# A change to a kernel

A Trainium2 kernel in raw Bass. Each change is traced through the code before it is run; then its result is given, and at the end why.

## The inputs

From the reference program:

~~~python
D_MODEL = 1024
BATCH = 1
SEQ = 256
DEPTH = 2
D_MIX = D_MODEL
N_MIXERS = 4
GROUP_W = D_MIX // N_MIXERS
MLA_HEADS = 4
MLA_V = GROUP_W // MLA_HEADS
MLA_NOPE = MLA_V
MLA_ROPE = MLA_NOPE // 2
MLA_Q_RANK = D_MODEL // 4
MLA_KV_RANK = D_MODEL // 8
ROPE_THETA = 10000.0
MAX_START = 4096
CONV_CH = GROUP_W
CONV_K = 3
GMLP_GROUPS = 4
GMLP_CHUNK = 128
NSA_HEADS = 4
NSA_DH = GROUP_W // NSA_HEADS
CMP_LEN = 32
CMP_STRIDE = 16
CMP_HIDDEN = 4 * NSA_DH
SEL_LEN = 64
N_SELECT = 16
WINDOW = 512
Q_BLOCK = 128
FORCE_SCORE = 1e4
D_FF = 7 * D_MODEL // 2
N_EXPERTS = 8
TOP_K = 2
EPS = 1e-6
NEG = -1e30
IN_SIZES = (MLA_Q_RANK, MLA_KV_RANK, MLA_ROPE,
            CONV_CH, CONV_CH, CONV_CH,
            GROUP_W, GROUP_W,
            NSA_HEADS * NSA_DH,
            NSA_DH, NSA_DH, NSA_DH, NSA_DH, NSA_DH, NSA_DH,
            NSA_HEADS * 3)
D_IN = sum(IN_SIZES)
kernel_name = 'hybrid_mla_conv_gmlp_nsa_moe'
~~~

The reference program's inputs, by name, type and shape:

~~~text
x: float32 [1, 256, 1024]
positions: int32 [1, 256]
attn_norm: float32 [2, 1024]
w_in: float32 [2, 1024, 2348]
mla_q_norm: float32 [2, 256]
mla_w_uq: float32 [2, 256, 384]
mla_kv_norm: float32 [2, 128]
mla_w_ukv: float32 [2, 128, 512]
conv_w: float32 [2, 3, 256]
gmlp_ln: float32 [2, 256]
gmlp_w_s: float32 [2, 4, 128, 128]
gmlp_b_s: float32 [2, 4, 128]
nsa_pe_k: float32 [2, 32, 64]
nsa_w1_k: float32 [2, 2048, 256]
nsa_w2_k: float32 [2, 256, 64]
nsa_pe_v: float32 [2, 32, 64]
nsa_w1_v: float32 [2, 2048, 256]
nsa_w2_v: float32 [2, 256, 64]
group_norm: float32 [2, 4, 256]
w_o: float32 [2, 1024, 1024]
ffn_norm: float32 [2, 1024]
dense_w_gate: float32 [1, 1024, 3584]
dense_w_up: float32 [1, 1024, 3584]
dense_w_down: float32 [1, 3584, 1024]
moe_router: float32 [1, 1024, 8]
moe_w_gate: float32 [1, 8, 1024, 3584]
moe_w_up: float32 [1, 8, 1024, 3584]
moe_w_down: float32 [1, 8, 3584, 1024]
final_norm: float32 [1024]
~~~

## The kernel

This version passes the check below. Parts that the changes do not touch are left out, as marked.

~~~python
from contextlib import ExitStack
import concourse.bass as bass
from concourse import mybir
ALU = mybir.AluOpType
ACT = mybir.ActivationFunctionType
F32 = mybir.dt.float32
F32R = mybir.dt.float32r
I32 = mybir.dt.int32
AX_X = mybir.AxisListType.X
P = 128
EPS = 1e-6
NEG = -1e30
TINY = 1.2e-38
NOPE, ROPE, HEADS = 64, 32, 4
QK = NOPE + ROPE
HALF = ROPE // 2
DH = 64
CMP_STRIDE, CMP_LEN = 16, 32
# ... lines 19 to 27 left out
def hybrid_trunk(nc, x, positions, rope_inv, attn_norm, w_in, mla_q_norm, mla_w_uq, mla_kv_norm, mla_w_ukv,
# ... lines 29 to 31 left out
    _, SEQ, D = x.shape
    L = attn_norm.shape[0]
# ... lines 34 to 39 left out
    GW = D // 4
    QR, KVR = mla_q_norm.shape[1], mla_kv_norm.shape[1]
    NC = SEQ // CMP_STRIDE - CMP_LEN // CMP_STRIDE + 1
    CH = nsa_w1_k.shape[2]
    assert NB == 2 and L == 2 and KT == 8 and FF % W == 0 and E == 8
    sizes = [QR, KVR, ROPE, GW, GW, GW, GW, GW, HEADS * DH] + [DH] * 6 + [HEADS * 3]
# ... lines 46 to 113 left out
    with ExitStack() as ctx:
# ... lines 115 to 118 left out
        bank = [ctx.enter_context(nc.psum_tensor(f"bank{i}", [P, W], F32)) for i in range(8)]
# ... lines 120 to 133 left out
        w_ukv = sb("w_ukv", [P, L, HEADS * 2 * DH])
        w2 = sb("w2", [P, L, 2, CH // P, DH])
# ... lines 136 to 141 left out
        conv_u = tsb("conv_u", [P, NB, GW])
# ... lines 143 to 159 left out
        hid_x, hid_z, hid_e = (conv_u[:, 0, i * 64:(i + 1) * 64] for i in range(3))
# ... lines 161 to 164 left out
        behind = tsb("behind", [P, NB * (HEADS + 1) * QK + NB * HEADS * QK + NB * HEADS * DH + 4 * NB * (HEADS + 1) * HALF])
# ... lines 166 to 219 left out
        fold = sb("fold", [P, 16])
        with nc.sbuf_tensor("fetch_2", [P, D], F32) as fetch_2:
            pass
        hidT = sb("hidT", [P, CH // P, 16])
        hidR = sb("hidR", [P, CH // P, HEADS, 32])
        kcT = sb("kcT", [P, 16])
        vcd = sb("vcd", [P, HEADS * DH])
# ... lines 227 to 357 left out
        s_hc = sem("compress_hidden_turned")
        s_hr = sem("compress_hidden_repeated")
        s_kcp = sem("compressed_kv_in_psum")
        s_kc = sem("compressed_kv_ready")
# ... lines 362 to 526 left out
        for l in range(L):
# ... lines 528 to 531 left out
            small(w2[:, l, 0, :, :], nsa_w2_k[l].rearrange("(k p) n -> p k n", p=P))
            small(w2[:, l, 1, :, :], nsa_w2_v[l].rearrange("(k p) n -> p k n", p=P))
# ... lines 534 to 650 left out
        def _(pool):
# ... lines 652 to 657 left out
            for t, v in ((ident, 0.0), (amask, 0.0), (tri, 1.0), (ones, 1.0), (neghalf, -0.5), (hidR, 0.0),
                         (vcd, 0.0), (pc, 0.0), (shift, 0.0), (carry, 0.0), (cmask, 0.0), (cvalid, 1.0),
# ... lines 660 to 728 left out
        def _(pe):
            def mm(o, lhsT, rhs, start, stop):
                return nc.tensor.matmul(o, lhsT, rhs, start=start, stop=stop)
# ... lines 732 to 771 left out
            def conv(l):
# ... lines 773 to 776 left out
                for b in range(NB):
                    o = bank[1][:, b * GW:(b + 1) * GW]
                    mm(o, ident[:, :], conv_k[:, 2, b, :], True, False)
                    for s in (1, 2):
                        last = mm(o, shift[:, s - 1, :], conv_k[:, 2 - s, b, :], False, b == 0 and s == 2)
                    if b:
                        for s in (1, 2):
                            last = mm(o, carry[:, s - 1, :], conv_k[:, 2 - s, b - 1, :], False, s == 2)
                last.then_inc(s_cv, 1)
            def product3(o, xh_, xl_, wh_, wl_, first, last):
                mm(o, xh_, wh_, first, False)
                mm(o, xh_, wl_, False, False)
                return mm(o, xl_, wh_, False, last)
# ... lines 790 to 802 left out
                                    product3(bank[4 + b][:, 0:n], pxh[:, k, b * P:(b + 1) * P],
                                             pxl[:, k, b * P:(b + 1) * P], first[:, 0, k * W:(k + 1) * W],
                                             first[:, 1, k * W:(k + 1) * W], k == 0, False)
                        if j == 0:
                            pe.wait_ge(s_pxl, 4 * l + 2 * hh + 2)
                        pe.wait_ge(s_inl, 2 * NIN * l + p + 1)
                        wh, wl = half_part(in_h, p, n), half_part(in_l, p, n)
                        for b in range(NB):
                            m = NB * j + b
                            if m >= 4 and hh == 0:
                                done = NIN * l + (m - 4) // 2 + 1
                                pe.wait_ge(s_pea if m % 2 == 0 else s_pev, done)
                            for k in range(0 if p else 2, KT // 2):
                                kk_ = KT // 2 * hh + k
                                i = product3(bank[4 + m % 4][:, 0:n], pxh[:, kk_, b * P:(b + 1) * P],
                                             pxl[:, kk_, b * P:(b + 1) * P], wh[:, k, :], wl[:, k, :],
                                             kk_ == 0, kk_ == KT - 1)
                            if hh:
                                i.then_inc(s_pp, 1)
                            elif b == NB - 1:
                                i.then_inc(s_inu, 1)
                        if p == 2 * NIN - 2:
                            raise_latents(l)
                            spatial(l)
            def raise_latents(l):
                pe.wait_ge(s_cT, l + 1)
                pe.wait_ge(s_pev, NIN * l + NIN - 1)
                for b in range(NB):
                    for k in range(QR // P):
                        mm(bank[2 * b][:, 0:HEADS * QK], cT[:, k, b * P:(b + 1) * P], w_uq[:, l, k, :],
                           k == 0, k == QR // P - 1)
                    mm(bank[(3, 7)[b]][:, :], cT[:, 2, b * P:(b + 1) * P], w_ukv[:, l, :],
                       True, True).then_inc(s_qp, 1)
            def spatial(l):
                pe.wait_ge(s_gv, l + 1)
                pe.wait_ge(s_yc, l + 1)
                if l == 0:
                    pe.wait_ge(s_ws, 1)
                sv = bank[1][:, :].rearrange("p (b n) -> p b n", b=NB)
                for g in range(4):
                    c = GW + g * DH
                    i = mm(sv[:, :, g * DH:(g + 1) * DH], wsT[:, l * 4 + g, :], gel[:, :, c:c + DH], True, True)
                i.then_inc(s_sv, 1)
            def turn_mla(l):
                pe.wait_ge(s_rope, l + 1)
                pe.wait_ge(s_qa, l + 1)
                for hd in range(HEADS):
                    for b in range(NB):
                        cs = slice((hd % 2) * SEQ + b * P, (hd % 2) * SEQ + (b + 1) * P)
                        turn(bank[2 * (hd // 2)][0:QK, cs], q5[:, b, hd, :])
                        i = turn(bank[3 + 4 * (hd // 2)][0:QK, cs], kk[:, b, hd, :])
                i.then_inc(s_qTp, 1)
            def turn_blocks(l):
                out_a = NIN * (l + 1)
                pe.wait_ge(s_pea, out_a)
                pe.wait_ge(s_pev, out_a)
                for j, c in enumerate((NKC, NVC)):
                    for odd in range(2):
                        for b in range(NB):
                            i = mm(bank[6][odd * DH:(odd + 1) * DH, j * P + b * DH:j * P + (b + 1) * DH],
                                   proj[:, b, c:c + DH], ident[:, odd::2], True, True)
                i.then_inc(s_zp, 1)
            def turn_nsa(l):
                pe.wait_ge(s_yg, l + 1)
                for j, c in enumerate((NKS, NKW)):
                    for b in range(NB):
                        turn(bank[1][0:DH, j * SEQ + b * P:j * SEQ + (b + 1) * P], proj[:, b, c:c + DH])
                for hd in range(HEADS):
                    for b in range(NB):
                        i = turn(bank[4 + hd // 2][0:DH, (hd % 2) * SEQ + b * P:(hd % 2) * SEQ + (b + 1) * P],
                                 proj[:, b, NQ + hd * DH:NQ + (hd + 1) * DH])
                i.then_inc(s_nTp, 1)
            def compress(l, j):
                if j == 0:
                    pe.wait_ge(s_blk, l + 1)
                q = chunk_mix[l] + NIN + j
                ring_ready(pe, q)
                w = wtile[q % RING].rearrange("p (k n) -> p k n", k=16)
                for k in range(16):
                    c = 32 * (k % 4)
# ... lines 883 to 899 stand in the diff
                i.then_inc(s_kcp, 1)
            def compressed_scores(l, b):
                pe.wait_ge(s_kc, l + 1)
                for hd in range(HEADS):
                    c = (b * HEADS + hd) * 16
                    i = mm(bank[6][:, c:c + NC], nqT[0:DH, hd, b * P:(b + 1) * P], kcT[0:DH, 0:NC], True, True)
                if b == NB - 1:
                    i.then_inc(s_scp, 1)
            def turn_compressed(l):
                pe.wait_ge(s_pc, l + 1)
                for b in range(NB):
                    i = turn(bank[6][:, b * P:(b + 1) * P], pc[:, b, :, :].rearrange("p h c -> p (h c)"))
                i.then_inc(s_pcp, 1)
            def compressed_values(l):
                pe.wait_ge(s_pcT, l + 1)
                for b in range(NB):
                    i = mm(bank[6][:, b * GW:(b + 1) * GW], pcT[:, b, :], vcd[:, :], True, True)
                i.then_inc(s_oc, 1)
            def scores(l, n):
                kind, b, hs = UNITS[n]
                m = l * NU + n
                if n == 0:
                    pe.wait_ge(s_qT, l + 1)
                    pe.wait_ge(s_mr, l + 1)
                elif n == 1:
                    pe.wait_ge(s_nT, l + 1)
                else:
                    pe.wait_ge(s_e, m - 1)
                width = (b + 1) * P
                mask = mask_r[:, 2 - b:3, :].rearrange("p (o b) k -> p o (b k)", o=1)
                mm(bank[n % 2][:, :].rearrange("p (h k) -> p h k", k=width), mask_r[:, 0, :],
                   mask.to_broadcast([P, len(hs), width]), True, False)
                for j, hd in enumerate(hs):
                    c = j * width
                    if kind == 0:
                        q_, k_ = qT[0:QK, hd, b * P:(b + 1) * P], kT[0:QK, hd, 0:width]
                    else:
                        q_, k_ = nqT[0:DH, hd, b * P:(b + 1) * P], nkT[0:DH, kind - 1, 0:width]
                    i = mm(bank[n % 2][:, c:c + width], q_, k_, False, j == len(hs) - 1)
                i.then_inc(s_sp, 1)
            def turn_probs(l, n):
                m = l * NU + n
                pe.wait_ge(s_e, m + 1)
                if n >= 2:
                    pe.wait_ge(s_tc, m - 1)
                for j in range(4):
                    i = turn(bank[2 + n % 2][:, j * P:(j + 1) * P], prob[:, n % 2, j * P:(j + 1) * P])
                i.then_inc(s_tp, 1)
            OUT_BANK = (7, 4, 5)
            def values(l, n):
                kind, b, hs = UNITS[n]
                pe.wait_ge(s_tc, l * NU + n + 1)
                for j, hd in enumerate(hs):
                    o = bank[OUT_BANK[kind]][:, b * GW + hd * DH:b * GW + (hd + 1) * DH]
                    for kb in range(b + 1):
                        v = (vv[:, kb, hd, :] if kind == 0
                             else proj[:, kb, (NVS, NVW)[kind - 1]:(NVS, NVW)[kind - 1] + DH])
                        c = (j * (b + 1) + kb) * P
                        i = mm(o, probT[:, n % 2, c:c + P], v, kb == 0, kb == b)
                i.then_inc(s_ov, 1)
            def attend(l):
                turn_mla(l)
                turn_blocks(l)
                turn_nsa(l)
                scores(l, 0)
                compress(l, 0)
                scores(l, 1)
                for n in range(NU):
                    turn_probs(l, n)
                    if n + 2 < NU:
                        scores(l, n + 2)
                    elif n == NU - 2:
                        output_part(l, 1, 0, (2, 3))
                    else:
                        output_part(l, 1, 0, (4, 5))
# ... lines 975 to 992 stand in the diff
            def turn_group(l, g):
                pe.wait_ge(s_gxs, 3 * l + (2, 1, 1, 3)[g])
                t = 4 * (3 * l + 1)
                if g == 1:
                    pe.wait_ge(s_ym, l + 1)
                elif g == 2:
                    pe.wait_ge(s_xTv, t + 2)
                elif g == 0:
                    pe.wait_ge(s_xTa, t + 2)
                for k in (2 * g, 2 * g + 1):
                    for b in range(NB):
                        i = turn(bank[TURN_BANK[g]][:, (k % 2) * SEQ + b * P:(k % 2) * SEQ + (b + 1) * P],
                                 xs[:, b, k * P:(k + 1) * P])
                i.then_inc(s_xp, 1)
            def output_part(l, b, j, ks):
                t = 4 * (3 * l + 1)
                q = chunk_mix[l] + NIN + 2 + j
                ring_ready(pe, q)
                tile = wtile[q % RING].rearrange("p (k n) -> p k n", k=KT)
                for k in ks:
                    g = k // 2
                    if k % 2 == 0:
                        pe.wait_ge(s_xTv if g % 2 else s_xTa, t + (4, 2, 2, 4)[g])
                    i = mm(bank[WO_BANK[b][j]][:, :], xT[:, k, b * P:(b + 1) * P], tile[:, k, :],
                           k == 2, k == KT - 1)
                return i
            def output(l):
                output_part(l, 0, 1, (2, 3, 4, 5))
                output_part(l, 1, 1, (2, 3, 4, 5))
                pe.wait_ge(s_xTa, 4 * (3 * l + 1) + 4)
                output_part(l, 0, 0, (2, 3, 4, 5, 0, 1))
                output_part(l, 0, 1, (0, 1))
                output_part(l, 1, 0, (0, 1))
                output_part(l, 1, 1, (0, 1))
                turn_group(l, 3)
                for b in range(NB):
                    for j in range(2):
                        output_part(l, b, j, (KT - 2, KT - 1)).then_inc(s_wo, 1)
            def ffn(f, blocks, c=0, g=0):
                def turn_hidden(n):
                    pe.wait_ge(s_hid, c * FS + (n + 1))
                    for b in range(blocks):
                        for k in range(4):
                            last = turn(bank[2 + b if blocks == 2 else 1][:, k * P:(k + 1) * P], hid[:, b, k * P:(k + 1) * P])
                    last.then_inc(s_hT, 1)
                def piece(j):
                    part, n, hh = ORDER[j]
                    pe.wait_ge(s_lo, g * PIECES + (j + 1))
                    wh, wl = part_h[:, j % PARTS, :], part_l[:, j % PARTS, :]
                    if part < 2:
                        if (part, hh) == (0, 0):
                            past(pe, s_sg, c * FS + n)
                        if (part, hh) == (1, 0):
                            past(pe, s_hid, c * FS + n)
                            if blocks == 2:
                                past(pe, s_hTl, c * FS + n)
                        for b in range(blocks):
                            for k in range(4):
                                if blocks == 2 and j < 2 and b == 0 and k % 2 == 0:
                                    pe.wait_ge(s_xl, 2 * j + k // 2 + 1)
                                ks, xs_ = slice(k * W, (k + 1) * W), slice(b * P, (b + 1) * P)
                                last = product3(bank[2 * part + b][:, :], xh[:, 4 * hh + k, xs_],
                                                xl[:, 4 * hh + k, xs_], wh[:, ks], wl[:, ks],
                                                hh == 0 and k == 0, hh == 1 and k == 3)
                    else:
                        if hh == 0:
                            pe.wait_ge(s_hTl, c * FS + (n + 1))
                        for b in range(blocks):
                            for k in range(2):
                                for side in range(2):
                                    ks = slice(k * D + side * W, k * D + (side + 1) * W)
                                    xs_ = slice((2 * hh + k) * P, (2 * hh + k + 1) * P)
                                    last = product3(bank[4 + 2 * b + side][:, :], hTh[:, b, xs_], hTl[:, b, xs_],
                                                    wh[:, ks], wl[:, ks], n == 0 and hh == 0 and k == 0,
                                                    n == FS - 1 and hh == 1 and k == 1)
                    last.then_inc(s_used, 1)
                for j in range(PIECES - 2):
                    piece(j)
                    part, n, hh = ORDER[j]
                    if (part, hh) == (0, 0) and n:
# ... lines 1073 to 1076 left out
            def gather(n):
                pe.wait_ge(s_gm, n + 1)
                for k in range(KT):
                    for b in range(NB):
                        last = mm(bank[6 + k // 4][:, (k % 4) * P:(k % 4 + 1) * P], xs[:, b, k * P:(k + 1) * P],
# ... lines 1082 to 1101 left out
            def warm(count):
                for _ in range(count):
                    mm(bank[7][:, :], part_h[:, 0, 0:P], part_h[:, 0, 0:W], True, True)
# ... lines 1105 to 1107 left out
            for i in range(KT // 2):
                pe.wait_ge(s_xTv if i % 2 else s_xTa, t + 2 * (i // 2 + 1))
                for k in (2 * i, 2 * i + 1):
                    c = 32 * (k % 4)
                    last = mm(bank[0][c:c + 32, 0:SEQ], w_r4[:, k, :], xT[:, k, :],
# ... lines 1113 to 1118 left out
            for b in range(NB):
                last = mm(bank[1][:, b * E:(b + 1) * E], lgT[:, b * P:(b + 1) * P], fold[:, 0:E], True, True)
# ... lines 1121 to 1123 left out
            mm(bank[2][:, 0:2 * E], tri[:, :], rsg[:, 1].rearrange("p b e -> p (b e)"), True, False)
            mm(bank[2][:, E:2 * E], ones[:, :], rsg[:, 1, 0, :], False, True).then_inc(s_rk, 1)
            for b in range(NB):
                last = mm(bank[0][:, 0:E], ones[:, :], rsg[:, 1, b, :], b == 0, b == NB - 1)
            last.then_inc(s_rk, 1)
            warm(1)
            def scatter(m):
                pe.wait_ge(s_ye, m + 1)
                for b in range(NB):
                    for half in range(2):
                        last = mm(bank[6 - 2 * b + half][:, :], ggT[:, b, :], ye[:, half * W:(half + 1) * W],
                                  True, True)
                last.then_inc(s_ysp, 1)
            def gather_expert(e, r):
                if e == 0:
                    if r == 0:
                        pe.wait_ge(s_xs, 1)
                    for k in range(KT // 2):
                        for b in range(NB):
# ... lines 1143 to 1145 left out
                            last = mm(gather_bank(e, r)[:, k * P:(k + 1) * P], xs[:, b, kk_ * P:(kk_ + 1) * P],
# ... lines 1147 to 1153 left out
                if NARROW[e]:
                    for k in range(KT):
                        for b in range(NB):
                            last = mm(gather_bank(e, 0)[:, k * FEW:(k + 1) * FEW], xs[:, b, k * P:(k + 1) * P],
# ... lines 1158 to 1160 left out
                for k in range(KT // 2):
                    for b in range(NB):
                        kk_ = KT // 2 * r + k
                        last = mm(gather_bank(e, r)[:, k * P:(k + 1) * P], xs[:, b, kk_ * P:(kk_ + 1) * P],
# ... lines 1165 to 1171 left out
            def scatter_last(r):
# ... lines 1173 to 1177 left out
                mm(bank[(6, 7, 4, 5)[r]][:, :], ggT[:, b, :], ye[:, half * W:(half + 1) * W], True, True).then_inc(m_ysp, 1)
# ... lines 1179 to 1188 left out
            def narrow_piece(j):
# ... lines 1190 to 1193 left out
                if part < 2:
# ... lines 1195 to 1202 left out
                    for k in range(ks):
                        for t in range(2):
                            kk_, at_ = i * ks + k, k * n + t * wide
                            last = mm(bank[2 * part][t * FEW:(t + 1) * FEW, 0:wide], xn[:, kk_, :],
                                      w[:, at_:at_ + wide], kk_ == 0, kk_ == KT - 1)
                else:
# ... lines 1209 to 1213 left out
                    for k in range(2):
                        for side in range(2):
                            kk_, at_ = 2 * i + k, k * D + side * W
                            t, c = divmod(kk_, wide // P)
                            last = mm(bank[7][side * FEW:(side + 1) * FEW, :],
# ... lines 1219 to 1292 left out
        def _(act):
# ... lines 1294 to 1360 left out
            for l in range(L):
# ... lines 1362 to 1438 left out
                for j in range(2):
                    copy(nqT[0:DH, 2 * j:2 * j + 2, :].rearrange("p h t -> p (h t)"), bank[4 + j][0:DH, :], DH ** -0.5)
                copy(nkT[0:DH, :, :].rearrange("p h t -> p (h t)"), bank[1][0:DH, :]).then_inc(s_nT, 1)
# ... lines 1442 to 1447 left out
                for n, (kind, b, hs) in enumerate(UNITS):
# ... lines 1449 to 1453 left out
                    for j, hd in enumerate(hs):
                        i = nc.scalar.activation(
                            prob[:, n % 2, j * width:(j + 1) * width], bank[n % 2][:, j * width:(j + 1) * width],
                            ACT.Exp, bias=nmax[:, n % 2, j:j + 1],
                            accum_out=psums[:, kind, b * HEADS + hd:b * HEADS + hd + 1])
# ... lines 1459 to 1461 left out
                    if n == 1:
                        act.wait_ge(s_hp, 2 * l + 2)
                        copy(conv_u[:, :, :].rearrange("p b c -> p (b c)"), bank[6][:, :]).then_inc(s_hg, 1)
# ... lines 1465 to 1475 left out
                    if n == 6:
                        act.wait_ge(s_scm, l + 1)
                        nc.scalar.activation(pc[:, :, :, 0:NC].rearrange("p b h c -> p (b h) c"), sc[:, :, 0:NC],
# ... lines 1479 to 1628 left out
        def _(dve):
# ... lines 1630 to 1641 left out
            link(nc.vector.tensor_reduce(fold[:, :], ident[:, :].rearrange("p (c r) -> p r c", c=4)[:, 0:16, :],
# ... lines 1643 to 1682 left out
            for l in range(L):
# ... lines 1684 to 1697 left out
                for j, (c, n) in enumerate(IN_CHUNKS):
# ... lines 1699 to 1713 left out
                    if j == NIN - 3:
# ... lines 1715 to 1723 left out
                        link(tt(conv_u[:, :, :], proj[:, :, CC:CC + GW], proj[:, :, CHV:CHV + GW], ALU.mult))
                        for k in range(3):
                            w = cw_row[:, l:l + 1, k * GW:(k + 1) * GW].to_broadcast([P, NB, GW])
                            i = tt(conv_k[:, k, :, :], conv_u[:, :, :], w, ALU.mult)
# ... lines 1728 to 1742 left out
                    if j == NIN - 2:
# ... lines 1744 to 1747 left out
                        i.then_inc(s_mv, 1)
                        dve.wait_ge(s_grs, l + 1)
                        for b in range(NB):
                            link(ts(gel[:, b, GW:], gel[:, b, GW:], mv[:, b, 0:1], rs[:, 6 + b:7 + b],
                                    ALU.subtract, ALU.mult))
                        tt(gel[:, :, GW:], gel[:, :, GW:], ln_row[:, l:l + 1, :].to_broadcast([P, NB, GW]),
                           ALU.mult).then_inc(s_gv, 1)
                        dve.wait_ge(s_cv, l + 1)
                        tt(y[:, :, GW:2 * GW], bank[1][:, :].rearrange("p (b n) -> p b n", b=NB),
                           proj[:, :, CB:CB + GW], ALU.mult).then_inc(s_yc, 1)
                        dve.wait_ge(s_yc, l + 1)
                        dve.wait_ge(s_qa, l + 1)
                        if l == 0:
                            dve.wait_ge(s_sin, 1)
                        x1, x2 = q5[:, :, :, NOPE:NOPE + HALF], q5[:, :, :, NOPE + HALF:]
                        five = [P, NB, HEADS + 1, HALF]
                        cos_b = cos_t[:, :, None, :].to_broadcast(five)
                        sin_b = sin_t[:, :, None, :].to_broadcast(five)
                        tt(rt[:, 0], x1, cos_b, ALU.mult)
                        tt(rt[:, 1], x2, sin_b, ALU.mult)
                        tt(rt[:, 2], x1, sin_b, ALU.mult)
                        link(tt(rt[:, 3], x2, cos_b, ALU.mult))
                        tt(x1, rt[:, 0], rt[:, 1], ALU.subtract)
                        link(tt(x2, rt[:, 2], rt[:, 3], ALU.add))
                        for b in range(NB):
                            i = nc.vector.tensor_copy(kk[:, b, :, NOPE:],
                                                      q5[:, b, HEADS:HEADS + 1, NOPE:].to_broadcast([P, HEADS, ROPE]))
                        i.then_inc(s_rope, 1)
                        dve.wait_ge(s_sv, l + 1)
                        for g in range(4):
                            i = nc.vector.scalar_tensor_tensor(
                                out=y[:, :, 2 * GW + g * DH:2 * GW + (g + 1) * DH],
                                in0=bank[1][:, :].rearrange("p (b n) -> p b n", b=NB)[:, :, g * DH:(g + 1) * DH],
                                scalar=columns("bs", 4 * l + g), in1=gel[:, :, g * DH:(g + 1) * DH],
                                op0=ALU.add, op1=ALU.mult)
                        i.then_inc(s_yg, 1)
                        dve.wait_ge(s_yg, l + 1)
                dve.wait_ge(s_zp, l + 1)
                nc.vector.memset(blk[:, :, :, NC:, :].rearrange("p j a c r -> p (j a) (c r)"), 0.0)
                for j, name in enumerate(("pe_k", "pe_v")):
                    z = bank[6][:, j * P:(j + 1) * P].rearrange("p (c r) -> p c r", r=8)
                    for a in range(2):
                        c = row_at[name] + 16 * l + 8 * a
                        pe_ = cols[:, None, c:c + 8].to_broadcast([P, NC, 8])
                        i = tt(blk[:, j, a, 0:NC, :], z[:, a:a + NC, :], pe_, ALU.add)
                i.then_inc(s_blk, 1)
                def row_max(n):
                    kind, b, hs = UNITS[n]
                    m = l * NU + n
                    dve.wait_ge(s_sp, m + 1)
                    if n >= 2:
                        dve.wait_ge(s_e, m - 1)
                    nc.vector.tensor_reduce(
                        nmax[:, n % 2, 0:len(hs)],
                        bank[n % 2][:, :].rearrange("p (h k) -> p h k", h=len(hs)), AX_X, ALU.max,
                        negate=True).then_inc(s_mx, 1)
                for n in range(NU):
                    row_max(n)
                    if n == 3:
                        dve.wait_ge(s_hc, l + 1)
                        link(nc.vector.tensor_copy(hid_x, bank[6][:, 0:64]))
                        link(tt(hid_z, hid_x, hid_x, ALU.mult))
                        link(ts(hid_z, hid_z, GELU_CUBE, 1.0, ALU.mult, ALU.add))
                        tt(hid_z, hid_z, hid_x, ALU.mult).then_inc(s_hg, 1)
                    if n == 4:
                        dve.wait_ge(s_ov, l * NU + 3)
                        link(nc.vector.reciprocal(prec[:, 0, :], psums[:, 0, :]))
                        for b in range(NB):
                            i = tt(y[:, b, 0:GW].rearrange("p (h d) -> p h d", d=DH),
                                   bank[7][:, b * GW:(b + 1) * GW].rearrange("p (h d) -> p h d", d=DH),
                                   prec[:, 0, b * HEADS:(b + 1) * HEADS, None].to_broadcast([P, HEADS, DH]),
                                   ALU.mult)
                        i.then_inc(s_ym, 1)
                        dve.wait_ge(s_ym, l + 1)
                        dve.wait_ge(s_hr, 2 * l + 1)
                        link(ts(hid_e, hid_e, 1.0, None, ALU.add))
                        link(nc.vector.reciprocal(hid_e, hid_e))
                        x_, e_ = (v.rearrange("p (j t c) -> p j t c", j=2, t=2)[:, :, :, 0:NC] for v in (hid_x, hid_e))
                        tt(hidT[:, :, 0:NC], x_[:, 0], e_[:, 0], ALU.mult)
                        spread_ = [P, 2, HEADS, NC]
# ... lines 1828 to 1839 stand in the diff
                        scale_group(2).then_inc(s_gxs, 1)
                        dve.wait_ge(s_gex, l + 1)
                        link(ts(gexp[:, :, :], gexp[:, :, :], 1.0, None, ALU.add))
# ... lines 1843 to 1848 stand in the diff
                                    cmask[:, b:b + 1, 0:NC].to_broadcast([P, HEADS, NC]), ALU.add))
                        link(nc.vector.tensor_reduce(scm[:, :], sc[:, :, 0:NC], AX_X, ALU.max))
                        tt(sc[:, :, 0:NC], sc[:, :, 0:NC], scm[:, :, None].to_broadcast([P, NB * HEADS, NC]),
                           ALU.subtract).then_inc(s_scm, 1)
                    if n == 7:
                        group_out(l, 1, 7)
                        dve.wait_ge(s_pc, l + 1)
                        link(nc.vector.tensor_reduce(pcs[:, :], pc[:, :, :, 0:NC].rearrange("p b h c -> p (b h) c"),
                                                     AX_X, ALU.add))
                        dve.wait_ge(s_pcp, l + 1)
                        nc.vector.tensor_copy(pcT[:, :, :].rearrange("p b t -> p (b t)"),
                                              bank[6][:, 0:NB * P]).then_inc(s_pcT, 1)
                        link(nc.vector.reciprocal(pcs[:, :], pcs[:, :]))
                        link(tt(pcs[:, :].rearrange("p (b h) -> p b h", b=NB),
                                pcs[:, :].rearrange("p (b h) -> p b h", b=NB),
                                cvalid[:, :, None].to_broadcast([P, NB, HEADS]), ALU.mult))
                    if n == 8:
                        dve.wait_ge(s_gsc, 3 * l + 2)
                        scale_group(0).then_inc(s_gxs, 1)
                dve.wait_ge(s_ov, l * NU + NU)
                link(nc.vector.reciprocal(prec[:, 1:, :], psums[:, 1:, :]))
                full = [P, NB * HEADS, DH]
                def spread(ap):
                    return ap[:, :, None].to_broadcast(full)
                def heads(ap):
                    return ap.rearrange("p (h d) -> p h d", d=DH)
                gate3 = gsig[:, :, :].rearrange("p b (h k) -> p (b h) k", k=3)
                tt(coef[:, 0, :], pcs[:, :], gate3[:, :, 0], ALU.mult)
                tt(coef[:, 1, :], prec[:, 1, :], gate3[:, :, 1], ALU.mult)
                link(tt(coef[:, 2, :], prec[:, 2, :], gate3[:, :, 2], ALU.mult))
                dve.wait_ge(s_oc, l + 1)
                t0 = nsa_t[:, 0].rearrange("p b (h d) -> p (b h) d", d=DH)
                t1 = nsa_t[:, 1].rearrange("p b (h d) -> p (b h) d", d=DH)
                tt(t0, heads(bank[6][:, :]), spread(coef[:, 0, :]), ALU.mult)
                link(tt(t1, heads(bank[4][:, :]), spread(coef[:, 1, :]), ALU.mult))
                link(tt(t0, t0, t1, ALU.add))
                link(tt(t1, heads(bank[5][:, :]), spread(coef[:, 2, :]), ALU.mult))
                tt(y[:, :, 3 * GW:], nsa_t[:, 0], nsa_t[:, 1], ALU.add).then_inc(s_y, 1)
                dve.wait_ge(s_gsc, 3 * l + 3)
                scale_group(3).then_inc(s_gxs, 1)
                for j in AHEAD[0]:
                    if l:
                        split_moe(j)
                    else:
                        split(l, j)
                group_out(l, 3, 3)
                for b in range(NB):
                    for j in range(2):
                        dve.wait_ge(s_wo, 4 * l + 2 * b + j + 1)
                        tt(h[:, b, j * W:(j + 1) * W], h[:, b, j * W:(j + 1) * W],
                           bank[WO_BANK[b][j]][:, :], ALU.add).then_inc(s_hb, 1)
                dve.wait_ge(s_hb, 4 * (l + 1))
                dve.sem_inc(s_h, 1)
                dve.sem_inc(s_y, 1)
                if l:
                    turned(3 * l + 2)
                else:
                    for k in range(KT):
                        if k % 2 == 0:
                            dve.wait_ge(s_xh, k // 2 + 1)
                        i = nc.vector.scalar_tensor_tensor(
                            out=xl[:, k, :], in0=bank[FFN_BANK[k // 2]][:, (k % 2) * SEQ:(k % 2 + 1) * SEQ],
                            scalar=columns("ffn", k), in1=xh[:, k, :].bitcast(F32),
                            op0=ALU.mult, op1=ALU.subtract)
                        i.then_inc(s_xl if k % 2 else s_xTv, 1)
                    def ffn(f, blocks, c=0, g=0):
                        def product(n):
                            dve.wait_ge(s_sg, c * FS + (n + 1))
                            dve.wait_ge(s_used, f * PIECES + (AT[1, n, 1] + 1))
                            past(dve, s_hT, c * FS + n)
                            for b in range(blocks):
                                if blocks == 2:
                                    i = nc.vector.scalar_tensor_tensor(
                                        out=hid[:, b, :], in0=bank[2 + b][:, :], scalar=rs[:, b:b + 1],
                                        in1=sg[:, b, :], op0=ALU.mult, op1=ALU.mult)
                                else:
                                    i = tt(hid[:, b, :], bank[2 + b][:, :], sg[:, b, :], ALU.mult)
                            i.then_inc(s_hid, 1)
                        def turned_out(n):
                            dve.wait_ge(s_hTh, c * FS + (n + 1))
# ... lines 1929 to 2180 left out
~~~

## The check

Each version is built for the chip and then run in the instruction-level simulator with its race detector on. The run must end, and the outputs must be finite and agree with the reference within bounds. A version can fail by a data race, a semaphore race, a deadlock, NaN or inf, wrong values, a read of memory that it has not written, or a refusal by the build. The simulator fills memory that was never written with NaN and refuses most reads of bytes that still belong to an earlier tile.

## Change 1, to the kernel above

~~~diff
--- before.py
+++ after.py
@@ -883,17 +883,20 @@
                     i = mm(bank[6][c:c + 32, j * CH:(j + 1) * CH], blk[:, j, k // 8, :, k % 8], w[:, k, :],
                            k < 4, k >= 12)
                 i.then_inc(s_hp, 1)
-            def turn_hidden_blocks(l):
+            def turn_hidden_blocks(l, j):
                 pe.wait_ge(s_hg, 2 * l + 1)
-                for j in range(2):
-                    for t in range(CH // P):
-                        i = mm(bank[6][:, j * 32 + t * 16:j * 32 + (t + 1) * 16],
-                               conv_u[:, j, t * P:(t + 1) * P], fold[:, :], True, True)
-                i.then_inc(s_hc, 1)
-            def compressed_rows(l):
+                for t in range(CH // P):
+                    i = mm(bank[6][:, j * 32 + t * 16:j * 32 + (t + 1) * 16],
+                           conv_u[:, j, t * P:(t + 1) * P], fold[:, :], True, True)
+                if j:
+                    i.then_inc(s_hc, 1)
+            def compressed_keys(l):
                 pe.wait_ge(s_hr, 2 * l + 2)
                 for t in range(CH // P):
-                    mm(bank[6][0:DH, 128:128 + NC], w2[:, l, 0, t, :], hidT[:, t, 0:NC], t == 0, t == CH // P - 1)
+                    i = mm(bank[6][0:DH, 128:128 + NC], w2[:, l, 0, t, :], hidT[:, t, 0:NC], t == 0, t == CH // P - 1)
+                i.then_inc(s_kcp, 1)
+            def compressed_rows(l):
+                pe.wait_ge(s_kc, l + 1)
                 for t in range(CH // P):
                     i = mm(bank[6][:, 192:192 + DH], hidR[:, t, :, :].rearrange("p h c -> p (h c)"),
                            w2[:, l, 1, t, :], t == 0, t == CH // P - 1)
@@ -975,18 +978,19 @@
                     values(l, n)
                     if n == 0:
                         compress(l, 1)
-                    if n == 1:
-                        turn_hidden_blocks(l)
+                    if n in (1, 2):
+                        turn_hidden_blocks(l, n - 1)
                     if n == 3:
+                        compressed_keys(l)
+                    if n == 4:
                         compressed_rows(l)
-                    if n == 4:
                         compressed_scores(l, 0)
                     if n == 5:
                         turn_group(l, 1)
                         compressed_scores(l, 1)
                     if n == 6:
+                        turn_group(l, 2)
                         turn_compressed(l)
-                        turn_group(l, 2)
                     if n == 7:
                         compressed_values(l)
                         turn_group(l, 0)
@@ -1828,12 +1832,8 @@
                         tt(hidR[:, :, :, 0:NC], x_[:, 1, :, None, :].to_broadcast(spread_),
                            e_[:, 1, :, None, :].to_broadcast(spread_), ALU.mult).then_inc(s_hr, 1)
                     if n == 5:
-                        dve.wait_ge(s_kcp, l + 1)
-                        nc.vector.tensor_copy(kcT[0:DH, 0:NC], bank[6][0:DH, 128:128 + NC])
-                        for hd in range(HEADS):
-                            i = nc.vector.tensor_copy(vcd[32 * hd:32 * hd + 32, hd * DH:(hd + 1) * DH],
-                                                      bank[6][32 * hd:32 * hd + 32, 192:192 + DH])
-                        i.then_inc(s_kc, 1)
+                        dve.wait_ge(s_kcp, 2 * l + 1)
+                        nc.vector.tensor_copy(kcT[0:DH, 0:NC], bank[6][0:DH, 128:128 + NC]).then_inc(s_kc, 1)
                         dve.wait_ge(s_gsc, 3 * l + 1)
                         dve.wait_ge(s_xp, XB * (3 * l + 1))
                         scale_group(1)
@@ -1843,6 +1843,9 @@
                         link(nc.vector.reciprocal(gsig[:, :, :], gexp[:, :, :]))
                     if n == 6:
                         dve.wait_ge(s_scp, l + 1)
+                        for hd in range(HEADS):
+                            nc.vector.tensor_copy(vcd[32 * hd:32 * hd + 32, hd * DH:(hd + 1) * DH],
+                                                  bank[6][32 * hd:32 * hd + 32, 192:192 + DH])
                         for b in range(NB):
                             link(tt(sc[:, b * HEADS:(b + 1) * HEADS, :][:, :, 0:NC],
                                     bank[6][:, b * 64:(b + 1) * 64].rearrange("p (h c) -> p h c", c=16)[:, :, 0:NC],
~~~

### Trace

1. Hunks.
- PE: `turn_hidden_blocks` takes `j`. Each call writes bank 6 columns 32j to 32j+31, and only j=1 raises `s_hc`.
- PE: `compressed_keys` (bank 6 columns 128:143) is split off and raises `s_kcp`. `compressed_rows` (columns 192:256) now waits for `s_kc` and raises `s_kcp` again.
- `attend`: hidden turns at n=1 and n=2, keys at n=3, rows and scores 0 at n=4, and `turn_group(l, 2)` before `turn_compressed` at n=6.
- DVE n=5: wait becomes `2 * l + 1`; only kcT is copied, and that copy raises `s_kc`.
- DVE n=6: the four vcd copies now follow the `s_scp` wait.

2. Sizes. NC = 256/16 - 2 + 1 = 15. `compress` fills bank 6 with two CH-wide pieces that ACT copies whole into conv_u (2 x 256), so CH = 256 and CH//P = 2. A block of width 128 fits four heads and one of width 256 fits two. That gives three units per kind and NU = 9, which agrees with `if n == 8`.

3. Hidden turns. Both calls wait for `s_hg` 2l+1, which ACT's `copy(conv_u...)` raises at n=1. That copy ends the only read of bank 6 at that time. j=0 writes columns 0:32 and j=1 writes 32:64, each matmul with start and stop true, so no sum is left open for a later start to spoil. DVE reads `bank[6][:, 0:64]` after `s_hc` l+1. The Trainium skill's TensorE page states that matmuls start and complete in program order, so the increment on the last j=1 matmul covers j=0.

4. Does DVE overwrite conv_u while the later j=1 call reads it? hid_x, hid_z and hid_e lie in `conv_u[:, 0, 0:192]`, and j=1 reads `conv_u[:, 1, ...]`. DVE writes them only after `dve.wait_ge(s_hc, l + 1)` in any case. Closed twice over.

5. `s_hc` now comes after PE's values(2), which needs `s_tc` 3 (l=0), and DVE waits for it at n=3 before row_max(4). The printed DVE loop raises no `s_tc`, so the probT copies are elsewhere, presumably on ACT. Can that copy depend on row_max(4)? At ACT n=1, `act.wait_ge(s_hp, 2 * l + 2)` needs compress(1), which follows values(0) and hence copy 0. So copy 0 comes before that block. Likewise DVE waits for `s_scp` at n=6, before row_max(7). PE raises it after values(5), so copy 5 cannot follow exp(7). Copy n therefore sits no later than ACT iteration n+1, before its special blocks, if the loop is regular. Copy 2 then needs exp(3), hence row_max(3), and DVE has issued that before its n=3 block. It needs scores(3), issued at PE n=1. No cycle appears there.

6. One ACT block is left out: the one that computes hid_e after `s_hg` 2l+2 and raises `s_hr` 2l+1. A place at ACT n=2 would now block copy 2, while n=3 or n=4 after the copy would not. The printed lines do not place it. DVE consumes it at n=4 and its input is made at DVE n=3, so nothing printed points to n=2.

7. Keys. PE n=3 waits for `s_hr` 2l+2, raised by DVE n=4 on the hidR write after hidT. DVE n=4 needs `s_ov` l*NU+3, raised by values(2), already issued. scores(5) also comes before the keys, so row_max(5) is free. The keys write partitions 0:64 over two matmuls, start then stop, and raise `s_kcp`. The hidden columns were read before `s_hg` 2l+2.

8. `s_kcp` counts: l=0 gives 1 (keys) and 2 (rows); l=1 gives 3 and 4. DVE waits for 1, then 3. Rows cannot issue before `s_kc`, which follows that DVE wait, so the rows increment cannot meet the keys wait. At l=1, value 3 can only be the keys. All increments come from PE in order.

9. Rows against the kcT copy: does PE write bank 6 while DVE reads it? Between keys and rows PE issues turn_probs(4) in bank 2, scores(6) in bank 0 and values(4) in bank 4 or 5. `pe.wait_ge(s_kc, l + 1)` holds the rows until the copy completes. DVE raises `s_kc` before its n=5 waits on `s_gsc` and `s_xp`, so the PE wait depends only on row_max(5) and the keys. It is satisfiable.

10. Rows drop their own `s_hr` wait. PE already passed it in `compressed_keys` on the same queue, so hidR is ready. The first row matmul has start true and the second accumulates, with nothing between.

11. compressed_scores now follow the rows while vcd is not yet copied. They write columns 0:63 at b=0 and 64:127 at b=1; the rows stay at 192:256. Their start flags clear written bits in the bank but not data, as the Trainium skill's PSUM page says. The row sum is already closed, so its data stays. The scores read kcT, guarded by `s_kc`.

12. vcd copies at DVE n=6. `s_scp` is raised by the last score matmul, later than the rows in PE order, so the rows have landed. Does PE use bank 6 meanwhile? After scores 1, PE reaches scores(8) in bank 0, values(6) and turn_group(2). The next bank 6 write is `turn_compressed`, columns 0:256, which overwrites the row columns. It waits for `s_pc`, raised by ACT after `s_scm`, which DVE raises after the vcd copies. VectorE is strict FIFO on the same page, and linked operations follow those copies before `s_scm`. The overwrite is ordered.

13. vcd's reader, `compressed_values`, waits for `s_pcT`, raised at DVE n=7 after these copies. The off-diagonal zeros are still Pool's memset. Copy operands are unchanged, at partition starts 0, 32, 64 and 96. For l=1, overwriting vcd follows l=0's `s_oc` wait.

14. The swap at n=6: `turn_group(l, 2)` waits for `s_gxs` 3l+1 (DVE n=5) and `s_xTv` t+2. The latter matches `group_out(l, 1, 7)`, whose body is left out, at the top of DVE n=7. That stands before `dve.wait_ge(s_pc...)` and `dve.wait_ge(s_pcp...)`. Reaching it needs row_max(7), from scores(7) issued at PE n=5, and turn_group(1), also at n=5. Neither needs `turn_compressed`, so PE proceeds, turns group 2 and then raises `s_pcp`. The `s_xp` order of groups 1, 2, 0, 3 is unchanged. TURN_BANK is left out; the `s_ym`, `s_xTv` and `s_xTa` guards fit reuse of bank 7, and they travel with the call.

15. Storage: hidT, hidR, kcT and vcd overlie fetch_2's former bytes. vcd's final read in compressed_values is unmoved, and it is later on PE than the moved hidR read. The fetch's guard is not printed, but one covering that vcd read also covers hidR.

16. Weighing. No printed access lost its order. The riskiest new access is the delayed vcd read of bank 6 columns 192:256; the `s_scp` wait closes it before and the `s_scm` to `s_pc` chain closes it after. The remaining doubt is a hang from the unseen ACT hid_e block. The expected result is a pass.

Verdict before the run: it passes the check (chance of passing: 87 in 100).

### Result

The version passed the check. It also gave the right result on a Trainium2 chip.

## Why change 1 passed

A near version failed with a data race:

~~~text
PsumBankConflict: PSUM bank conflict (core 0): PE WRITE(bank6) and the earlier DVE READ(bank6) both use PSUM bank 6, partitions 0-31, and nothing orders them: the earlier instruction is DVE instruction #98 and engine PE is only synchronized with DVE instructions through #97.
Prior Instruction I-11584 : DVE TensorCopy wait:S[compressed_kv_in_psum]>=1 out=[dt.float32@kcT_set:[[16, 64], [1, 15]]] in=[dt.float32@bank6_set+128:[[512, 64], [1, 15]]]  update:S[compressed_kv_ready]++1
[cut]
~~~

From that version to this one:

~~~diff
--- before.py
+++ after.py
@@ -897,4 +897,5 @@
                 i.then_inc(s_kcp, 1)
             def compressed_rows(l):
+                pe.wait_ge(s_kc, l + 1)
                 for t in range(CH // P):
                     i = mm(bank[6][:, 192:192 + DH], hidR[:, t, :, :].rearrange("p h c -> p (h c)"),
~~~

The easiest place to break is bank 6 between the key product and the row product. `compressed_keys` writes columns 128 to 142 and raises `s_kcp`. DVE waits for `2 * l + 1` and copies those columns to kcT. PE then goes on to `compressed_rows`, which writes columns 192 to 255 of the same bank on all partitions.

The columns are disjoint, but the PSUM page of the Trainium skill forbids two engines in one bank and 32-partition quadrant at once, whatever the addresses. `pe.wait_ge(s_kc, l + 1)` at the head of `compressed_rows` keeps the row matmuls behind the copy that raises `s_kc`.

The near version lacks only that line. Its message names the kcT copy, DVE instruction #98, as the earlier read in bank 6, with PE synchronized only through #97. The PE instruction is not printed. It is likely the first row matmul, because the scores that follow already wait for `s_kc`. The near version on a chip: not run.

The wait also keeps the second `s_kcp` increment of a layer behind DVE's wait. The vcd copies follow `s_scp`. `turn_compressed` waits for `s_pc`, which follows `s_scm`, raised after those copies on DVE.

The trace in hindsight. The forecast was right. Step 9 decided it: it asked whether PE writes bank 6 while DVE reads it and closed the question with `pe.wait_ge(s_kc, l + 1)`, the very line whose absence the near version's message shows. Step 16 ranked the vcd read as riskiest instead, though the shown failure concerns kcT. Steps 5 and 6 rest on ACT code left out (the probT copies and the hid_e block), step 12 on the body of `link`, step 14 on `group_out` and TURN_BANK, step 15 on the fetch's guard. The result settles the doubt about a hang from the hid_e block: the run ended, with right values, in the simulator and on a chip.

To carry over. When one PSUM bank's products, in the same 32-partition quadrant, are split so that another engine copies the first while TensorE goes on to the second, check that the second is ordered after the copy's completion, even if their columns are disjoint.
